# A change to a kernel

A Trainium2 kernel in Tile. Each change is traced through the code before it is run; then its result is given, and at the end why.

## The inputs

From the reference program:

~~~python
D_MODEL = 2048
BATCH = 1
SEQ = 256
DEPTH = 2
HEAD_DIM = 128
D_MIX = D_MODEL
N_HEADS_A = 10
N_HEADS_B = 6
N_HEADS_C = 8
N_HEADS_D = 8
IDX_HEADS = 16
IDX_DIM = 64
TOPK_MAX = 256
DILATED = ((128, 1), (512, 4), (2048, 16))
BLOCK = 128
ROPE_THETA = 10000.0
EPS = 1e-6
A_Q = N_HEADS_A * HEAD_DIM
IDX_Q = IDX_HEADS * IDX_DIM
B_W = N_HEADS_B * HEAD_DIM
C_W = N_HEADS_C * HEAD_DIM
D_W = N_HEADS_D * HEAD_DIM
SPLIT0 = (A_Q, HEAD_DIM, HEAD_DIM, IDX_Q, IDX_DIM, IDX_HEADS, B_W, B_W, B_W, D_MIX)
SPLIT1 = (C_W, C_W, C_W, D_W, D_W, D_W, N_HEADS_D, D_MIX)
IN0 = sum(SPLIT0)
IN1 = sum(SPLIT1)
F32 = jnp.float32
DEPTH_2 = 1
GDN_HEADS = 8
GDN_HEAD_DIM = 128
GDN_WIDTH = GDN_HEADS * GDN_HEAD_DIM
GDN_CONV = 4
GDN_CHUNK = 64
RWKV_HEAD_DIM = 64
RWKV_HEADS = 16
RWKV_WIDTH = RWKV_HEADS * RWKV_HEAD_DIM
RWKV_DECAY_LORA = 96
RWKV_ICLR_LORA = 96
RWKV_SHIFT_COLS = 3 * RWKV_WIDTH + RWKV_DECAY_LORA + RWKV_ICLR_LORA
RWKV_LN_EPS = 64e-5
S5_GROUP = 16
S5_WIDTH = 1024
def setup_inputs(seed=0):
    out = dict(first_inputs(seed))
    for name, value in second_inputs(seed + 1).items():
        if name != "x":
            out[name + "_2"] = value
    return out
def setup_inputs(seed=0):
    import zlib
    import numpy as np
    out = dict(_drawn_inputs(seed))
    spreads = {}
    factors = {}
    for name, (base, spread) in spreads.items():
        noise = np.random.default_rng([zlib.crc32(name.encode()), seed]).standard_normal(out[name].shape)
        drawn = base * np.exp(spread * noise) if base else spread * noise
        out[name] = __import__('jax').numpy.asarray(drawn.astype(out[name].dtype))
    for name, factor in factors.items():
        out[name] = (out[name] * factor).astype(out[name].dtype)
    return out
~~~

## The kernel

This version passes the check below. Parts that the changes do not touch are left out, as marked.

~~~python
from contextlib import ExitStack
import numpy as np
import concourse.bass as bass
import concourse.tile as tile
from concourse import mybir
from concourse.masks import make_identity
F32 = mybir.dt.float32
F32R = mybir.dt.float32r
AF = mybir.ActivationFunctionType
ALU = mybir.AluOpType
AX = mybir.AxisListType
PSUM = bass.MemoryType.PSUM
DRAM = bass.MemoryType.DRAM
D = 2048
S = 256
KT = 16
EPS = 1e-6
NEG = -1.0e30
MARK = -3.0e38
LAT = dict(small=12.0, turn=2.5, bc=8.5, fd=10.0, fb=1.2, fh=0.8, z=0.3, sm=8.85, pt=1.42, st=6.0, ix=0.55, top=9.0, s5=11.0, inv=34.0, pr=1.3,
           prz=1.6, feat=15.0, prod=2.2, c1=1.25, c3=1.3, gn=11.0, sc=6.5, conv=22.5, ln=4.1, rw=2.3, rb=9.0, gp=1.0,
           kt=1.0, gu=3.25, gc=1.3, gR=1.5, go=1.0, gg=7.2)
class Flow:
    def __init__(self, K, gen, ring):
        self.K, self.gen, self.ring, self.turn = K, gen, ring, 0
        self.ready, self.done, self.count = K.clock, False, 0
    def step(self):
        K = self.K
        keep = K.ring, K.turn
        K.ring, K.turn = self.ring, self.turn
# ... lines 31 to 40 left out
        K.ring, K.turn = keep
class Parts(tuple):
    def __new__(cls, both):
        self = super().__new__(cls, (both[:, :, 0], both[:, :, 1]))
        self.both = both
        return self
class Ker:
# ... lines 48 to 50 left out
        self.after = self.hook = lambda: None
        self.ahead, self.order = lambda kc: None, []
        self.pc = self.pool("const", 1)
# ... lines 54 to 59 left out
        self.pd = self.pool("dr", 1, space=DRAM)
        self.consts()
    def pool(self, name, bufs, es=None, **k):
        return (es or self.es).enter_context(self.tc.tile_pool(name=name, bufs=bufs, **k))
    def t(self, pool, shape, tag, dt=F32, **k):
        self.n += 1
        return pool.tile(list(shape), dt, tag=tag, name=f"{tag}_{self.n}", **k)
    def ps(self):
        i = self.ring[self.turn % len(self.ring)]
        self.turn += 1
        return self.t(self.pm[i], [128, 512], f"ps{i}")
    def drain(self, f, count=1 << 30):
        while not f.done and f.count < count:
            f.step()
    def dbg(self, name, ap):
        if name in self.a:
            self.nc.sync.dma_start(self.a[name], ap)
    def cload(self, name, shape=None, src=None):
        t = self.t(self.pc, shape or self.a[name].shape, name)
        self.nc.scalar.dma_start(t, src if src is not None else self.a[name])
        return t
    def consts(self):
        nc = self.nc
        self.ident = self.t(self.pc, [128, 128], "ident")
        make_identity(nc, self.ident)
        self.ones = self.t(self.pc, [128, 128], "ones")
        nc.gpsimd.memset(self.ones, 1.0)
        self.mhalf = self.t(self.pc, [128, 64], "mhalf")
        nc.gpsimd.memset(self.mhalf, -0.5)
        with self.tc.high_priority(offset=40000):
            warm = self.t(self.pc, [128, 1], "warm")
            self.act(warm, self.mhalf[:, 0:1], AF.Tanh)
            self.dummies(self.ident, 8)
    def dummies(self, m, n):
        p = self.t(self.pm[1], [128, 512], "ps1")
        for _ in range(n):
            self.nc.tensor.matmul(p[:, 0:128], self.ident, m, start=True, stop=True)
    def tt(self, out, a, b, op, eng=None):
        return (eng or self.nc.vector).tensor_tensor(out=out, in0=a, in1=b, op=op)
    def stt(self, out, a, s, b, op0, op1, **k):
        return self.nc.vector.scalar_tensor_tensor(out=out, in0=a, scalar=s, in1=b, op0=op0, op1=op1, **k)
    def ts(self, out, a, s1, s2, op0, op1=None, eng=None, **k):
        e = eng or self.nc.vector
        if op1 is None:
            return e.tensor_scalar(out=out, in0=a, scalar1=s1, scalar2=None, op0=op0, **k)
        return e.tensor_scalar(out=out, in0=a, scalar1=s1, scalar2=s2, op0=op0, op1=op1, **k)
    def act(self, out, a, f, **k):
        return self.nc.scalar.activation(out=out, in_=a, func=f, **k)
    def mm(self, out, l, r, st=True, sp=True, **k):
        n = int(np.prod(r.shape[1:])) / 2.4
        self.clock += n if r.dtype == F32R else 4 * n * l.shape[0] / 128
        i = self.nc.tensor.matmul(out, l, r, start=st, stop=sp, **k)
        self.last = i.ins
        return i
    def tr(self, out, a):
        self.clock += 4 * a.shape[0] / 2.4
        return self.nc.tensor.transpose(out, a, self.ident)
    def flow(self, gen, ring):
        f = Flow(self, gen, ring)
        self.flows.append(f)
        return f
    def tick(self):
        for f in list(self.flows):
            while not f.done and f.ready <= self.clock:
                f.step()
    def rsqrt(self, out, a, n):
        self.nc.gpsimd.tensor_tensor(out=out, in0=a, in1=self.mhalf[:, 0:n], op=ALU.pow)
    def split(self, h, l, src, scale=None):
        if scale is None:
            i = self.nc.scalar.copy(h, src)
            j = self.tt(l, src, h.bitcast(F32), ALU.subtract)
        else:
            i = self.act(h, src, AF.Copy, scale=scale)
            j = self.stt(l, src, scale, h.bitcast(F32), ALU.mult, ALU.subtract)
        return [i.ins, j.ins]
    def linked(self):
        es = ExitStack()
        for i in self.order:
            es.enter_context(self.tc.issue_after(i))
        return es
    KC = 2
    HP, HPE = 5000, 4600
    def weights(self, w, blocks, nk=KT, pool=None, KC=KC):
        runs, off = [], 0
        for c0, n in [r for b in blocks for r in (b if isinstance(b, list) else [b])]:
            if runs and runs[-1][0] + runs[-1][1] == c0:
                runs[-1][1] += n
            else:
                runs.append([c0, n, off])
            off += n
        for kc in range(0, nk, KC):
          self.ahead(kc)
          with self.tc.high_priority(offset=self.HP), self.linked():
            raw = self.t(self.pw, [128, KC, off], "raw", bufs=6)
            for c0, n, o in runs:
                d = self.nc.sync.dma_start(
                    raw[:, :, o:o + n],
                    w[kc * 128:(kc + KC) * 128, c0:c0 + n].rearrange("(k p) c -> p k c", p=128))
            h, l = (self.t(pool or self.pw, [128, KC, off], tag, F32R, bufs=8 if pool else 3) for tag in ("wh", "wl"))
            i = self.split(h, l, raw)
            self.lastw = i[1]
          if self.order:
              self.order = [d.ins] + i
          yield kc, h, l
    def projW(self, w, blocks, x, evac, nk=KT, need=None):
        xh, xl = x
        pt = self.t(self.pp, [128, 4, S], "pj")
        for kc, h, l in self.weights(w, blocks, nk):
            for k in range(self.KC):
                kk = kc + k
                o = 0
                for b, blk in enumerate(blocks):
                    n = sum(r[1] for r in blk) if isinstance(blk, list) else blk[1]
                    wh, wl = h[:, k, o:o + n], l[:, k, o:o + n]
                    st = kk == 0 and b % 2 == 0
                    sp = kk == nk - 1
                    kw = dict(skip_group_check=True)
                    self.mm(pt[0:n, b], wh, xh[:, kk], st, False, **kw)
                    self.mm(pt[0:n, b], wh, xl[:, kk], False, False, **kw)
                    self.mm(pt[0:n, b], wl, xh[:, kk], False, sp, **kw)
                    o += n
                    self.tick()
        if self.must is not None:
            self.drain(self.must)
        if need is not None:
            need()
        with self.tc.high_priority(offset=self.HPE):
            evac(pt)
        self.after()
    def projW2(self, w, blocks, x, evac, dst, need=None):
        for o in range(0, len(blocks), 2):
            pt = self.t(self.pp, [128, 2, 2, S], "pj")
            for kc, h, l in self.weights(w, blocks[o:o + 2], KC=4):
                for k in range(4):
                    kk = kc + k
                    for b in range(2):
                        bs = slice(b * 128, b * 128 + 128)
                        self.mm(pt[:, b].rearrange("p a s -> p (a s)"), h[:, k, bs],
                                x.both[:, kk].rearrange("p a s -> p (a s)"), kk == 0, False)
                        self.mm(pt[:, b, 0], l[:, k, bs], x[0][:, kk], False, kk == KT - 1)
                        self.tick()
            if o == 0:
                e = dst()
            with self.tc.high_priority(offset=self.HPE):
                self.nc.scalar.copy(e[:, o:o + 2], pt[:, :, 1])
                self.tt(e[:, o:o + 2], pt[:, :, 0], e[:, o:o + 2], ALU.add)
        if self.must is not None:
            self.drain(self.must)
        if need is not None:
            need()
        with self.tc.high_priority(offset=self.HPE):
            evac(e)
        self.after()
    def projT(self, w, c0, n, x, evac, nk=KT):
        xh, xl = x
        pt = self.t(self.pp, [128, 2, 512], "pj")
        for kc, h, l in self.weights(w, [(c0, n)], nk):
            for k in range(self.KC):
                kk = kc + k
                for t in range(2):
                    ts = slice(t * 128, t * 128 + 128)
                    st, sp = kk == 0, kk == nk - 1
                    self.mm(pt[:, t, 0:n], xh[:, kk, ts], h[:, k, 0:n], st, False)
                    self.mm(pt[:, t, 0:n], xh[:, kk, ts], l[:, k, 0:n], False, False)
                    self.mm(pt[:, t, 0:n], xl[:, kk, ts], h[:, k, 0:n], False, sp)
                    self.tick()
        if self.must is not None:
            self.drain(self.must)
        with self.tc.high_priority(offset=self.HPE):
            evac(pt)
        self.after()
    def projT2(self, w, c0, n, x, evac, pool):
        xh, xl = x
        parts = list(self.weights(w, [(c0, n)], pool=pool))
        for t in range(2):
            ts = slice(t * 128, t * 128 + 128)
            pt = self.t(self.pp, [128, 2, 512], "pj")[:, 0]
            for kc, h, l in parts:
                for k in range(self.KC):
                    kk = kc + k
                    st, sp = kk == 0, kk == KT - 1
                    self.mm(pt[:, 0:n], xh[:, kk, ts], h[:, k, 0:n], st, False)
                    self.mm(pt[:, 0:n], xh[:, kk, ts], l[:, k, 0:n], False, False)
                    self.mm(pt[:, 0:n], xl[:, kk, ts], h[:, k, 0:n], False, sp)
            evac(t, pt)
    def squares(self, xg, g, ss):
        for t in range(2):
            junk = self.t(self.pwk, [128, 512], "junk", bufs=2)
            self.act(junk, xg[:, t], AF.Square, accum_out=ss[:, t, g:g + 1])
    def feed(self, xg, g, x, nw, ss=None):
        if ss is not None:
            self.squares(xg, g, ss)
        for k2 in range(0, 4, 2):
            pt = self.ps().rearrange("p (k s) -> p k s", k=2)
            for k in range(2):
                for t in range(2):
                    self.tr(pt[:, k, t * 128:t * 128 + 128], xg[:, t, (k2 + k) * 128:(k2 + k) * 128 + 128])
            for k in range(2):
                kk = 4 * g + k2 + k
                i = self.split(x[0][:, kk], x[1][:, kk], pt[:, k], nw if isinstance(nw, float) else nw[:, kk:kk + 1])
        return i
    def rstd(self, ss, name, n=D, r=None):
        s1 = self.t(self.pc, [128, 2], name + "s")
        self.nc.vector.tensor_reduce(out=s1, in_=ss, axis=AX.X, op=ALU.add)
        self.ts(s1, s1, 1.0 / n, EPS, ALU.mult, ALU.add)
        r = self.t(self.pc, [128, 2], name) if r is None else r
        self.rsqrt(r, s1, 2)
        return r
    def bcast(self, r, name, o=None):
        o = self.t(self.pc, [128, S], name) if o is None else o
        def steps():
            dgs = []
            for t in range(2):
                dgs.append(self.t(self.pc, [128, 128], "dg", bufs=2))
                self.ts(dgs[t], self.ident, r[:, t:t + 1], None, ALU.mult)
            yield LAT["bc"]
            p = self.ps()
            for t in range(2):
                self.mm(p[:, t * 128:t * 128 + 128], self.ones, dgs[t])
            self.nc.scalar.copy(o, p[:, 0:S])
        self.must = self.flow(steps(), (0, 0, 0, 1))
        return o
    def xtiles(self, tag, pool=None):
        return Parts(self.t(pool or self.px, [128, KT, 2, S], tag, F32R))
    def rope(self, out, pt, nb, hd, C, T, rows=128):
        half = hd // 2
        A = self.t(self.pwk, [128, 4, S], "ropeA", bufs=2)
        B = self.t(self.pwk, [128, 4, S], "ropeB", bufs=2)
        bc = lambda ap, n: ap.unsqueeze(1).to_broadcast([n, nb, S])
        self.tt(A[0:rows, 0:nb], pt[0:rows, 0:nb], bc(C[0:rows], rows), ALU.mult)
        for p in range(0, rows, hd):
            lo, hi = slice(p, p + half), slice(p + half, p + hd)
            self.tt(B[lo, 0:nb], pt[hi, 0:nb], bc(T[hi], half), ALU.mult)
            self.tt(B[hi, 0:nb], pt[lo, 0:nb], bc(T[lo], half), ALU.mult)
        self.tt(out, A[0:rows, 0:nb], B[0:rows, 0:nb], ALU.add)
    def softmax_pair(self, q, ks, vs, bias, scale):
        nc = self.nc
        PT = [None, None]
# ... lines 298 to 301 left out
        for t in range(2):
            nk = 128 * (t + 1)
            z = self.ps()
            for j in range(2):
                self.mm(z[:, j * nk:(j + 1) * nk], q[:, j, t * 128:t * 128 + 128], ks[j][:, 0:nk])
            zb = self.t(self.pwk, [128, 2, 256], "zb", bufs=3)
            c = 2 * t
            for j in range(2):
                nc.vector.tensor_tensor_reduce(
                    out=zb[:, j, 0:nk], in0=z[:, j * nk:(j + 1) * nk], in1=bias(t, j), op0=ALU.add, op1=ALU.max,
                    scale=1.0, scalar=NEG * 4, accum_out=mx[:, c + j:c + j + 1])
            self.ts(mx[:, c:c + 2], mx[:, c:c + 2], -scale, None, ALU.mult)
            for j in range(2):
                self.act(zb[:, j, 0:nk], zb[:, j, 0:nk], AF.Exp, scale=scale, bias=mx[:, c + j:c + j + 1],
                         accum_out=sm[:, c + j:c + j + 1])
            nc.vector.reciprocal(ri[:, c:c + 2], sm[:, c:c + 2])
            for j in range(2):
                self.ts(zb[:, j, 0:nk], zb[:, j, 0:nk], ri[:, c + j:c + j + 1], None, ALU.mult)
# ... lines 320 to 323 left out
    def pv(self, q, p, vs, last):
        l1 = last
        PT = []
# ... lines 327 to 346 left out
        yield
    def gate_proj(self, w, c0, x, y, rbc, yo, need):
        def evac(g):
            def f(pt):
                gt = pt
                th = self.t(self.pwk, [128, 4, S], "ropeB", bufs=self.gb)
                self.tt(gt, pt, rbc.unsqueeze(1).to_broadcast([128, 4, S]), ALU.mult)
                self.act(th, gt, AF.Tanh, scale=0.5)
                self.stt(gt, th, 1.0, gt, ALU.add, ALU.mult)
                sl = slice(4 * g, 4 * g + 4)
                self.tt(gt, gt, y[:, sl], ALU.mult)
                self.split(yo[0][:, sl], yo[1][:, sl], gt, 0.5)
            return f
# ... lines 360 to 362 left out
    def out_proj(self, w, yo, xsrc, xdst, x, nw, ss):
        nc = self.nc
        for g in range(4):
            def evac(pt, g=g):
                xg = self.t(self.pwk, [128, 2, 512], "xg", bufs=2)
                sl = slice(g * 512, g * 512 + 512)
                nc.sync.dma_start(xg, xsrc[:, sl].rearrange("(t p) c -> p t c", p=128))
                self.tt(xg, pt, xg, ALU.add)
                nc.sync.dma_start(xdst[:, sl].rearrange("(t p) c -> p t c", p=128), xg)
                self.feed(xg, g, x, nw, ss)
            self.projT(w, g * 512, 512, yo, evac)
# ... lines 374 to 377 left out
        K.pwk, K.gb = K.pool("evenw", 2, es), 2
# ... lines 379 to 394 left out
        def ev_iq(pt, g):
            if g == 0:
                K.tt(rp, rp, rbc.unsqueeze(1).to_broadcast([128, 4, S]), ALU.mult)
            K.rope(iq[:, 4 * g:4 * g + 4], pt, 4, 64, C2, T2)
        def ev_small(pt):
            K.rope(ka.unsqueeze(1), pt[:, 0:1], 1, 128, C1, T1)
            K.tt(vaT, pt[:, 1], rbc, ALU.mult)
            K.rope(ik[0:64].unsqueeze(1), pt[:, 2:3], 1, 64, C2, T2, rows=64)
            nc.vector.tensor_copy(ik[64:128], ik[0:64])
            K.tt(iwz[0:16], pt[64:80, 2], rbc[64:80], ALU.mult)
        def turn_small():
            yield LAT["small"]
            p = K.ps()
            for t in range(2):
                K.mm(p[:, t * 16:t * 16 + 16], iwz[:, t * 128:t * 128 + 128], K.ident[:, 0:16])
                K.tr(p[:, 256 + t * 128:384 + t * 128], vaT[:, t * 128:t * 128 + 128])
            nc.vector.tensor_copy(iw, p[:, 0:32].rearrange("p (t c) -> p t c", t=2))
            nc.scalar.copy(va, p[:, 256:512].rearrange("p (t c) -> p t c", t=2))
# ... lines 413 to 466 left out
        for dst, o, c0 in ((y, 10, 2640), (kb, 0, 3408)):
# ... lines 468 to 471 left out
            def ev_v(pt, g=g):
                for t in range(2):
                    K.act(vb[:, t, g * 384:g * 384 + 384], pt[:, t, 0:384], AF.Copy, scale=r[:, t:t + 1])
            K.projT(w, 4176 + g * 384, 384, x, ev_v)
        have += [kb, vb]
        K.yt = yo()
        K.gate_proj(w, 4944, x, y, rbc, K.yt, lambda g: K.drain(fl, 2 * g + 2))
        K.drain(fl)
def odd_layer(K, x, rbc, r, yo):
    nc, a = K.nc, K.a
    with ExitStack() as es:
        pl = K.pool("odd", 1, es)
        K.pwk, K.gb = K.pool("oddw", 2, es), 1
# ... lines 485 to 494 left out
        scale = 128 ** -0.5
        def qk(c0, dst):
            for g in range(2):
                K.projW2(w, [(c0 + (4 * g + b) * 128, 128) for b in range(4)], x,
                         lambda pt: K.tt(pt, pt, rbc.unsqueeze(1).to_broadcast([128, 4, S]), ALU.mult),
                         lambda: dst[:, 4 * g:4 * g + 4])
# ... lines 501 to 505 left out
            def ev_c(pt, g=g):
                for t in range(2):
                    K.act(vc[:, t, g * 512:g * 512 + 512], pt[:, t], AF.Copy, scale=r[:, t:t + 1])
# ... lines 509 to 542 left out
            def ev_d(pt, g=g):
                for t in range(2):
                    K.act(vd[:, t, g * 344:g * 344 + 344], pt[:, t, 0:344], AF.Copy, scale=r[:, t:t + 1])
# ... lines 546 to 586 left out
        K.yt = yo()
        K.gate_proj(w, 6152, x, y, rbc, K.yt, lambda g: K.drain(fl, 2 * g - 2))
        K.drain(fl)
def first_block(K):
# ... lines 591 to 596 left out
    py = K.pool("y0", 1, ey)
    def spare(p):
        t = K.t(p, [128, 8192], "y")
        return t[:, 0:4096], t[:, 4096:8192]
    T = {}
    xall, scr = spare(py)
    xgs = [xall[:, 1024 * g:1024 * g + 1024].rearrange("p (t c) -> p t c", t=2) for g in range(4)]
    with K.tc.high_priority(offset=20000):
# ... lines 605 to 628 left out
    K.ahead = ahead
    def hooks():
        ha, hb = spare(py)
        T.update(s5_params(K, ha, hb))
        yield
    rot0 = hooks()
    K.hook = lambda: next(rot0, None)
# ... lines 636 to 640 left out
        K.pwk = K.pool("out0", 2, es)
# ... lines 642 to 649 left out
    K.after = lambda: [next(rot) for _ in range(next(many, 0))]
    odd_layer(K, xt1, rb1, r1, lambda: K.xtiles("y", py1))
    K.close_y = ey.close
    return x1, K.yt, T, prm
MAGIC = 12582912.0
TWO_PI = (6.28125, 0.0019340515136718750, 1.2516975402832031e-06, 4.1206960786332465e-10)
def s5_params(K, ha, hb):
    nc, a = K.nc, K.a
    T = {"b": K.t(K.pd, [8, 128, 4, 256], "s5b"), "c": K.t(K.pd, [8, 128, 256], "s5c"),
# ... lines 659 to 673 left out
    B = hb[0:64, 2048:4096]
# ... lines 675 to 702 left out
    K.act(tn, x, AF.Tanh, scale=0.5)
# ... lines 704 to 715 left out
    K.act(ck, r8, AF.Sin, scale=0.5)
# ... lines 717 to 762 left out
    X = hb[:, 0:2048].rearrange("p (k r j c) -> p k r j c", k=8, r=2, j=2)
# ... lines 764 to 772 left out
        st = st2[(k // 2 + 3) % 5]
# ... lines 774 to 776 left out
def s5_rotations(K, T, ha, hb):
# ... lines 778 to 781 left out
    for k in range(8):
# ... lines 783 to 785 left out
        for b in (0, 2):
            PQ = K.t(K.pw, [128, 2, 512], "raw", bufs=6).rearrange("p a (b r m) -> p a b r m", b=2, r=2)
            P, Q = PQ[:, 0], PQ[:, 1]
# ... lines 789 to 800 left out
    def __getitem__(self, i):
        if isinstance(i, tuple):
            v = list.__getitem__(self, i[1])
            return v[(i[0],) + i[2:]] if len(i) > 2 else v[i[0]]
        return list.__getitem__(self, i)
class Block2:
    def __init__(self, K, x, r, rbc, es):
        self.K, self.x, self.r, self.rbc = K, x, r, rbc
        self.nc, self.a = K.nc, K.a
        self.w = K.a["w_in_2"][0]
        self.po = K.pool("outs", 1, es)
        self.pe = K.pool("evac", 4, es)
        self.o = [None] * 3
        self.nq, self.sums = 0, False
        self.rb4 = rbc.unsqueeze(1).to_broadcast([128, 4, S])
    def out(self, i):
        self.o[i] = self.K.t(self.po, [128, 8, S], f"o{i}")
    def groups(self, c0, n):
        return [[(c0 + (4 * g + b) * 128, 128) for b in range(4)] for g in range(n // 4)]
    def s5_u(self):
        K = self.K
# ... lines 822 to 825 left out
            def evac(pt, g=g):
                sl = slice(4 * g, 4 * g + 4)
                K.tt(pt, pt, self.rb4, ALU.mult)
                h, l = (K.t(self.pe, [128, 4, S], "ev", F32R) for _ in range(2))
                K.split(h, l, u[:, sl])
                for y, t in enumerate((h, l)):
                    for i in range(4):
                        self.nc.sync.dma_start(self.ud[sl, i, y].rearrange("k r s -> r k s"),
                                               t.bitcast(F32)[32 * i:32 * i + 32])
            K.projW2(self.w, blocks, self.x, evac, lambda: u[:, 4 * g:4 * g + 4])
    def s5(self, pl, T, prm):
        K, nc = self.K, self.nc
        u = self.o[2]
        n = lambda tag="s5w", dt=F32: K.t(pl, [128, 2, S], tag, dt, bufs={"s5w": 2, "s5x": 4}.get(tag, 1))
        def operands(k, i):
            rb, b = n("s5r"), n("bt", F32R)
            nc.sync.dma_start(rb, T["b"][k, :, i:i + 2])
            nc.scalar.copy(b, rb)
            ru, u = n("s5r"), n("us", F32R)
            for x in (0, 64):
                nc.sync.dma_start(ru[x:x + 64], self.ud[k, i:i + 2].rearrange("i y r s -> (y r) i s"))
            nc.scalar.copy(u, ru)
            return b, u
        for k in range(8):
            ct = K.t(pl, [128, 2, 128], "ct")
            nc.sync.dma_start(ct, T["c"][k].rearrange("p (a c) -> p a c", a=2))
            X = []
# ... lines 853 to 855 left out
            for i in range(4):
# ... lines 857 to 865 left out
                A, B = n(), n()
# ... lines 867 to 874 left out
                Q = B
                A, B = n("s5x"), A
# ... lines 877 to 905 left out
    def s5_glu(self, prm):
        K = self.K
        y = self.o[2]
        for g in range(2):
            def evac(pt, g=g):
                th = K.t(self.pe, [128, 4, S], "ev")
                for b in range(4):
                    K.act(th[:, b], pt[:, b], AF.Tanh, scale=0.5, bias=prm["glubh"][:, 4 * g + b:4 * g + b + 1])
                sl = slice(4 * g, 4 * g + 4)
                K.stt(y[:, sl], th, 1.0, y[:, sl], ALU.add, ALU.mult)
            K.projW(self.a["s5_glu_w_2"][0], [((4 * g + b) * 128, 128) for b in range(4)], self.g2, evac, nk=8)
    def rwkv_feats(self, pl, prm, C):
        K, nc, a = self.K, self.nc, self.a
        f = K.t(K.pd, [24, 128, S], "rf")
        wl, al = K.t(pl, [96, S], "wl"), K.t(pl, [96, S], "al")
        baz = K.t(pl, [128, S], "baz")
        nc.gpsimd.memset(baz, 0.0)
        def staged():
            fp = K.t(self.pe, [128, 4, S + 1], "ev")
            nc.gpsimd.memset(fp[:, :, 0:1], 0.0)
            return fp
        def ev_l(pt):
            fp = staged()
            K.tt(fp[0:96, 0:2, 1:S + 1], pt[0:96, 0:2], self.rbc[0:96].unsqueeze(1).to_broadcast([96, 2, S]), ALU.mult)
            K.tt(baz[0:16], pt[96:112, 0], self.rbc[96:112], ALU.mult)
            tm = K.t(self.pe, [128, 4, S], "ev")
            for b, dst in ((0, wl), (1, al)):
                K.act(tm[0:96, b], fp[0:96, b, 1:S + 1], AF.Copy, scale=prm["omul"][0:96, b:b + 1])
                K.stt(dst, fp[0:96, b, 0:S], prm["mul"][0:96, b:b + 1], tm[0:96, b], ALU.mult, ALU.add)
            K.act(wl, wl, AF.Tanh)
        K.projW(self.w, [[(7184, 96), (4096, 16)], [(7280, 96)]], self.x, ev_l)
        def evac(fp, blks, norms=None):
            K.tt(fp[:, :, 1:S + 1], fp[:, :, 1:S + 1], self.rb4, ALU.mult)
            tm = K.t(self.pe, [128, 4, S], "ev")
            for b, c in enumerate(blks):
                K.act(tm[:, b], fp[:, b, 1:S + 1], AF.Copy, scale=prm["omu"][:, c:c + 1])
                K.stt(tm[:, b], fp[:, b, 0:S], prm["mu"][:, c:c + 1], tm[:, b], ALU.mult, ALU.add)
            if norms is not None:
                for b, c in enumerate(blks):
                    K.act(fp[:, b, 0:S], tm[:, b], AF.Square, scale=prm["kk"][:, c - 8:c - 7])
                    K.mm(norms[32 * b:32 * b + 32, 0:S], C["hsel"], fp[:, b, 0:S])
            for b in (0, 2):
                nc.sync.dma_start(f[blks[b]:blks[b] + 2].rearrange("b p s -> p b s"), tm[:, b:b + 2])
        def proj(blks, norms=None):
            fp = []
            def dst():
                fp.append(staged())
                return fp[0][:, :, 1:S + 1]
            K.projW2(self.w, [(4112 + 128 * c, 128) for c in blks], self.x, lambda pt: evac(fp[0], blks, norms), dst)
        rn = K.t(pl, [128, 2, S], "rn")
        p = K.ps().rearrange("p (g s) -> p g s", g=2)
        for g in range(2):
            proj(tuple(range(8 + 4 * g, 12 + 4 * g)), p[:, g])
        K.act(rn, p, AF.Ln, bias=C["eps"])
        K.act(rn, rn, AF.Exp, scale=-0.5)
        return f, wl, al, baz, rn, lambda q: proj((2 * q, 2 * q + 1, 16 + 2 * q, 17 + 2 * q))
    def images(self, pl):
        K, nc = self.K, self.nc
        z = K.t(pl, [128, 2048], "G8")[:, 0:520]
        nc.gpsimd.memset(z, 0.0)
        self.uim, self.dim_ = [], []
        for i in range(2):
            self.uim.append(K.t(K.pd, [16 * 4160], f"uim{i}"))
            self.dim_.append(K.t(K.pd, [16 * 4160], f"dim{i}"))
            nc.scalar.dma_start(self.dim_[i].rearrange("(p c) -> p c", p=128), z)
    def inverse64(self, pl, usrc, C, turn, n=8):
        K, nc = self.K, self.nc
# ... lines 973 to 979 left out
        LB = K.t(pl, [np_, 272], "LB")
# ... lines 981 to 987 left out
        for m in (2, 4, 8):
# ... lines 989 to 991 left out
            T = b4[0:np_, 272:272 + n_ * m * m].rearrange("q (p i j) -> q p i j", p=n_, i=m)
# ... lines 993 to 1022 left out
        def prod(l, r):
            p = K.ps()
            pv = p.rearrange("p (n s) -> p n s", s=64)
            for i in range(n):
                for d in range(2):
                    rows = slice(64 * d, 64 * d + 64)
                    K.mm(pv[rows, i], l[rows, i], r[rows, i])
            return pv
# ... lines 1031 to 1037 left out
        AT = K.t(pl, [128, n, 64], "AT")
# ... lines 1039 to 1041 left out
    def rwkv(self, pl, q, f, wl, al, rn, prm, C):
        K, nc = self.K, self.nc
# ... lines 1044 to 1053 left out
        bonw = K.t(pl, [128, 2, 128], "bonw")
# ... lines 1055 to 1057 left out
        cv = lambda ap: ap.rearrange("p i (c t) -> p i c t", c=4)
        def lora(u, src, bias):
            p = K.ps()
            o = d4[:, u]
            for i in range(2):
                K.mm(p[:, i * S:i * S + S], up[:, u, i * 128:i * 128 + 128], src)
                K.act(o[:, i], p[:, i * S:i * S + S], AF.Tanh, scale=0.5, bias=col(bias, i))
            return o
# ... lines 1066 to 1073 left out
        c0 = float(-0.5 * np.exp(-0.5))
# ... lines 1075 to 1082 left out
        K.act(E2, cum, AF.Exp, scale=-1.0)
        K.ts(aa, aa, 0.5, 0.5, ALU.mult, ALU.add)
        e4 = w4("e4")
        kk, k2 = e4[:, 0], e4[:, 1]
# ... lines 1087 to 1090 left out
        KR, BK = G8[:, 0], G8[:, 1]
# ... lines 1092 to 1110 left out
        W = K.t(self.po, [128, 4, 4, 128], "o0")
        E = K.t(pl, [128, 4, 4, 128], "E8")
        U = K.t(pl, [128, 8, 64], "h2")
        ST = K.t(pl, [128, 4, 4, 64], "a4")
        PC = K.t(pl, [64, 4, 4], "PC")
# ... lines 1116 to 1146 left out
        AT = yield from self.inverse64(pl, lambda d, rows: U[rows], C, q)
        G8 = K.t(pl, [128, 2048], "G8")
        part = lambda o, w=256: G8[:, o:o + w].rearrange("p (h s) -> p h s", s=64)
        Y = G8[:, 0:512].rearrange("p (c h s) -> p c h s", c=2, h=4)
# ... lines 1151 to 1201 left out
    def gdn_qkv(self, dst, which):
        K = self.K
        for g, blocks in enumerate(self.groups(0, 24)):
            if g not in which:
                continue
            def evac(pt, g=g):
                K.tt(pt, pt, self.rb4, ALU.mult)
                self.nc.sync.dma_start(dst[4 * g:4 * g + 4].rearrange("b p s -> p b s"), pt)
            K.projW2(self.w, blocks, self.x, evac, lambda: K.t(self.pe, [128, 4, S], "ev"))
            self.nq = g + 1
    def gdn_scalars(self, pl, baz, C):
        K, nc, a = self.K, self.nc, self.a
# ... lines 1214 to 1225 left out
        K.act(y, y, AF.Exp, scale=-1.0)
        K.act(y, y, AF.Ln, bias=K.ones[:, 0:1])
# ... lines 1228 to 1248 left out
    def gdn(self, pl, hf, src, sc, prm, C):
        K, nc = self.K, self.nc
# ... lines 1251 to 1253 left out
        KQ = K.t(pl, [128, 4, 2, 2, 128], "E8")
# ... lines 1255 to 1289 left out
        RW = K.t(pl, [128, 2, 2, 4], "RW")
# ... lines 1291 to 1307 left out
        RB = K.t(pl, [128, 2, 4, S], "G8")
        nc.sync.dma_start(RB.rearrange("p k h s -> p (k h s)"),
                          drw.rearrange("r s -> (r s)").partition_broadcast(128))
        for kind in range(2):
            rv = RB[:, kind].rearrange("p h (c t) -> p (h c) t", c=2)
            K.tt(rv, rv, C["gm"][:, kind * 128:kind * 128 + 128].unsqueeze(1).to_broadcast([128, 8, 128]), ALU.add)
        for h in range(4):
            for c in range(2):
                e = RB[:, :, h, c * 128:c * 128 + 128]
                K.act(e, e, AF.Exp, bias=cb[:, c, h:h + 1])
        yield LAT["rb"]
        for h in range(4):
# ... lines 1320 to 1325 left out
        UA = RB
        uu = UA[:, 0].rearrange("p h (c t) -> p (h c) t", c=2)
        AT = yield from self.inverse64(pl, lambda d, rows: uu[rows, :, 64 * d:64 * d + 64], C, hf)
# ... lines 1329 to 1331 left out
        for c in range(2):
            p = K.ps()
            for h in range(4):
                K.tr(pv4(p)[:, h], vf[:, h, c * 128:c * 128 + 128])
            K.tt(Vt[:, c], pv4(p), b4(bn[:, c, hs]), ALU.mult)
            yield 0.5
        Kt = K.t(pl, [128, 4, 128], "f2")
        p = K.ps()
        for h in range(4):
            K.tr(pv4(p)[:, h], KQ[:, h, 0, 0])
        K.tt(Kt, pv4(p), b4(kd), ALU.mult)
        yield LAT["kt"]
# ... lines 1344 to 1349 left out
        for c in range(2):
            R = Vt[:, c]
# ... lines 1352 to 1360 left out
            for h in range(4):
                K.mm(pv4(p)[lo, h], AT[lo, 2 * h + c], R[lo, h])
            nc.scalar.copy(vn[lo], pv4(p)[lo])
            yield LAT["gc"]
            p = K.ps()
            for h in range(4):
                K.mm(pv4(p)[hi, h], uu[lo, 2 * h + c, 64:128], vn[lo, h])
            K.tt(R[hi], pv4(p)[hi], R[hi], ALU.add)
            yield LAT["gR"]
            p = K.ps()
            for h in range(4):
                K.mm(pv4(p)[hi, h], AT[hi, 2 * h + c], R[hi, h])
            nc.scalar.copy(vn[hi], pv4(p)[hi])
            yield LAT["gc"]
            if c == 0:
                p = K.ps()
                for h in range(4):
                    K.mm(pv4(p)[:, h], Kt[:, h], vn[:, h])
                nc.scalar.copy(Sm, pv4(p))
            po = K.ps()
            for h in range(4):
                K.mm(pv4(po)[:, h], UA[:, 1, h, c * 128:c * 128 + 128], vn[:, h])
            if c == 0:
                nc.scalar.copy(og, pv4(po))
            else:
                p = K.ps()
                for h in range(4):
                    K.mm(pv4(p)[:, h], KQ[:, h, 1, 1], Sm[:, h])
                K.tt(og, pv4(p), b4(eR[:, 1]), ALU.mult)
                K.tt(og, pv4(po), og, ALU.add)
            yield LAT["go"]
            osq = c4[:, 1]
            ss, rs = K.t(pl, [128, 4], "gss"), K.t(pl, [128, 4], "grs")
            for h in range(4):
                K.act(osq[:, h], og[:, h], AF.Square, accum_out=ss[:, h:h + 1])
            K.ts(ss, ss, 1.0 / 128, EPS, ALU.mult, ALU.add)
            K.rsqrt(rs, ss, 4)
            K.tt(og, og, b4(rs), ALU.mult)
            yield LAT["gg"]
            p = K.ps()
            for h in range(4):
                K.tr(pv4(p)[:, h], og[:, h])
            K.act(self.o[0][:, hs, c * 128:c * 128 + 128], pv4(p), AF.Copy, scale=prm["gnw"])
    def gates(self, groups, dst):
        K, nc = self.K, self.nc
        bias = self.a["gate_b_2"][0].rearrange("n c -> (n c)")
        for gi in groups:
            def evac(pt, gi=gi):
                e = K.t(self.pe, [128, 2, 512], "ev")
                gb = K.t(self.pe, [128, 2, 512], "ev")[:, 0]
                nc.sync.dma_start(gb, bias[gi * 512:gi * 512 + 512].partition_broadcast(128))
                for t in range(2):
                    K.stt(e[:, t], pt[:, t], self.r[:, t:t + 1], gb, ALU.mult, ALU.add)
                K.act(e, e, AF.Tanh, scale=0.5)
                nc.sync.dma_start(dst[gi], e)
            K.projT(self.w, 10448 + gi * 512, 512, self.x, evac)
    def z_gate(self, pl, i, c0, factor, need=None):
        K = self.K
        oh, ol = (K.t(pl, [128, 8, S], tag, F32R) for tag in ("E8", "G8"))
        for g, blocks in enumerate(self.groups(c0, 8)):
            def evac(pt, g=g):
                sl = slice(4 * g, 4 * g + 4)
                z = pt
                th = K.t(self.pe, [128, 4, S], "ev")
                K.tt(z, pt, self.rb4, ALU.mult)
                K.act(th, z, AF.Tanh, scale=0.5)
                K.stt(z, th, 1.0, z, ALU.add, ALU.mult)
                K.tt(z, z, self.o[i][:, sl], ALU.mult)
                K.split(oh[:, sl], ol[:, sl], z, factor)
            K.projW2(self.w, blocks, self.x, evac, lambda: K.t(self.pe, [128, 4, S], "ev"),
                     need=need and (lambda g=g: need(g)))
        return oh, ol
    def branch(self, n, o2, gd, acc, m=None):
        K, nc = self.K, self.nc
        for g in range(4):
            def evac(pt, g=g):
                th = K.t(self.pe, [128, 2, 512], "ev")
                nc.sync.dma_start(th, gd[4 * n + g])
                K.stt(th, th, 1.0, pt, ALU.add, ALU.mult)
                if self.sums:
                    sm = K.t(self.pe, [128, 2, 512], "ev")
                    nc.sync.dma_start(sm, acc[g])
                    K.tt(th, th, sm, ALU.add)
                if m is None:
                    nc.sync.dma_start(acc[g], th)
                else:
                    K.feed(th, g, m, 0.5)
            K.projT(self.a["w_branch_2"][0, n], g * 512, 512, o2, evac, nk=8)
        self.sums = True
def load_params(K, rows, name, pool, dma, t=None, order=None):
    nc = K.nc
    t = K.t(pool, [128, 128], "prow") if t is None else t
    o = 0
    where = {}
    for key, ap, n in rows:
        d = dma(t[o:o + n], ap)
        if order is not None:
            order.append(d.ins)
        where[key] = (o, n)
        o += n
    p = K.ps()
    nc.tensor.transpose(p[:, 0:o], t[0:o], K.ident[0:o, 0:o])
    c = K.t(K.pc, [128, o], name + "c")
    nc.vector.tensor_copy(c, p[:, 0:o])
    return {key: c[:, w:w + n] for key, (w, n) in where.items()}
def params(K):
    with ExitStack() as es:
        return params_(K, K.pool("prows", 3, es))
def params_(K, pool):
    a, nc = K.a, K.nc
    rw = lambda ap: ap.rearrange("(b p) -> b p", p=128)
    prm = load_params(K, [("norm1", rw(a["norm1"]), 16),
                          ("norm2", rw(a["norm_w_2"][0]), 16), ("mu", rw(a["rwkv_mu_2"][0, 0:3072]), 24),
                          ("w0h", rw(a["rwkv_w0_2"][0]), 8), ("a0h", rw(a["rwkv_a0_2"][0]), 8),
                          ("kk", rw(a["rwkv_k_k_2"][0]), 8), ("ka", rw(a["rwkv_k_a_2"][0]), 8)], "pa", pool, nc.gpsimd.dma_start)
    prm.update(load_params(K, [("lnxw", rw(a["rwkv_lnx_w_2"][0]), 8), ("lnxb", rw(a["rwkv_lnx_b_2"][0]), 8),
                               ("rk", rw(a["rwkv_r_k_2"][0].rearrange("h n -> (h n)")), 8),
# ... lines 1478 to 1480 left out
    for h in ("w0h", "a0h", "glubh"):
        K.ts(prm[h], prm[h], 0.5, None, ALU.mult)
    prm["omu"] = K.t(K.pc, [128, 24], "omu")
    K.ts(prm["omu"], prm["mu"], -1.0, 1.0, ALU.mult, ALU.add)
    prm["oka"] = K.t(K.pc, [128, 8], "oka")
    K.ts(prm["oka"], prm["ka"], -1.0, 1.0, ALU.mult, ALU.add)
    prm["mul"], prm["omul"] = K.t(K.pc, [96, 2], "mul"), K.t(K.pc, [96, 2], "omul")
    nc.scalar.dma_start(prm["mul"], a["rwkv_mu_2"][0, 3072:3264].rearrange("(b p) -> p b", p=96))
    K.ts(prm["omul"], prm["mul"], -1.0, 1.0, ALU.mult, ALU.add)
    return prm
def block2_consts(K, pl, prm):
    nc, a = K.nc, K.a
    pk = K.t(pl, [128, a["c_pack"].shape[1]], "cpack")
    nc.sync.dma_start(pk, a["c_pack"])
    C = {}
    o = 0
    for name, n in PACK:
        C[name] = pk[:, o:o + n]
        o += n
    return C
PACK = [("ms", 64), ("mi", 64), ("off", 64), ("hsel", 32), ("blk1", 128), ("hot", 64), ("gm", 256),
        ("tri", 128), ("rsel", 256), ("rmask", 256), ("eps", 1), ("eps4", 1)]
def second_block(K, x1, yt, w_out1, T, prm):
    nc, a = K.nc, K.a
    es = K.es
    xt = K.xtiles("x")
    x2u = K.t(K.pd, [S, D], "x2u")
    ssA, ssB = K.t(K.pc, [128, 2, 4], "ssA"), K.t(K.pc, [128, 2, 4], "ssB")
    with ExitStack() as e2:
        K.pwk = K.pool("out1", 2, e2)
        for g in range(4):
            def evac(pt, g=g):
                sl = slice(g * 512, g * 512 + 512)
                xg = K.t(K.pwk, [128, 2, 512], "xg", bufs=2)
                xw = K.t(K.pwk, [128, 2, 512], "xw", bufs=2)
                gf = K.t(K.pwk, [128, 512], "gf", bufs=2)
                nc.sync.dma_start(gf, a["norm_f"][sl].partition_broadcast(128))
                nc.sync.dma_start(xg, x1[:, sl].rearrange("(t p) c -> p t c", p=128))
                if pt is not None:
                    K.tt(xg, pt, xg, ALU.add)
                K.tt(xw, xg, gf.unsqueeze(1).to_broadcast([128, 2, 512]), ALU.mult)
                nc.sync.dma_start(x2u[:, sl].rearrange("(t p) c -> p t c", p=128), xw)
                for t in range(2):
                    junk = K.t(K.pwk, [128, 512], "junk", bufs=2)
                    K.act(junk, xg[:, t], AF.Square, accum_out=ssA[:, t, g:g + 1])
                K.feed(xw, g, xt, prm["norm2"], ssB)
            if yt is None:
                evac(None)
            else:
                K.projT(w_out1, g * 512, 512, yt, evac)
        rf = K.rstd(ssA, "rf")
        s1 = K.t(K.pc, [128, 2], "s1b")
        nc.vector.tensor_reduce(out=s1, in_=ssB, axis=AX.X, op=ALU.add)
        K.tt(s1, s1, rf, ALU.mult)
        K.tt(s1, s1, rf, ALU.mult)
        K.ts(s1, s1, 1.0 / D, EPS, ALU.mult, ALU.add)
        r2 = K.t(K.pc, [128, 2], "r2")
        K.rsqrt(r2, s1, 2)
        K.tt(r2, r2, rf, ALU.mult)
        rbc = K.bcast(r2, "rb")
    K.close_y()
    with ExitStack() as e2:
        gd = K.t(K.pd, [12, 128, 2, 512], "gates")
        with ExitStack() as e3:
            B = Block2(K, xt, r2, rbc, e3)
            pcn = K.pool("b2c", 1, e3)
            C = block2_consts(K, pcn, prm)
            pr = K.pool("rec", 1, e3)
            B.images(pr)
            e4 = ExitStack()
            ps5 = K.pool("s5", 1, e4)
            f, wl, al, baz, rn, feats = B.rwkv_feats(pcn, prm, C)
            B.out(1)
            gq = K.t(K.pd, [24, 128, S], "gqkv")
            feats(0)
            nf, nr = [1], [0]
            def chains():
                for q in range(4):
                    while nf[0] <= q:
                        yield 1.0
                    yield from B.rwkv(pr, q, f, wl, al, rn, prm, C)
                    nr[0] += 1
                B.out(0)
                sc = yield from B.gdn_scalars(pcn, baz, C)
                while B.nq < 6:
                    yield 1.0
                for hf in range(2):
                    yield from B.gdn(pr, hf, gq, sc, prm, C)
                    yield
            main = K.flow(chains(), (0,))
            B.s5_u()
            side = K.flow(B.s5(ps5, T, prm), (1,))
            for q in range(1, 4):
                feats(q)
                nf[0] = q + 1
            for g in range(6):
                B.gdn_qkv(gq, (g,))
            B.gates((0, 1, 2, 4, 5, 6, 8, 9, 10), gd)
            K.drain(side)
            B.s5_glu(prm)
            for i, n in enumerate(("d_o0", "d_o1", "d_o2")):
                if n in a:
                    nc.sync.dma_start(a[n].rearrange("b p s -> p b s"), B.o[i])
            e4.close()
            pz = K.pool("zs", 1, e3)
            acc = K.t(K.pd, [4, 128, 2, 512], "acc")
            o2 = B.z_gate(pz, 2, 9424, 0.125)
            B.gates((11,), gd)
            B.branch(2, o2, gd, acc)
            while nr[0] < 4:
                main.step()
            o2 = B.z_gate(pz, 1, 7376, 0.5)
# ... lines 1593 to 1600 left out
        fin = K.t(pz, [128, 2, D], "fin")
        ssC = K.t(K.pc, [128, 2, 4], "ssC")
        out = a["out"].rearrange("b s d -> (b s) d")
        def operands(g):
            sl = slice(g * 512, g * 512 + 512)
            xg = K.t(pz, [128, 2, 512], "xg", bufs=2)
            gf = K.t(pz, [128, 512], "gf", bufs=2)
            nc.sync.dma_start(gf, a["final_norm_w_2"][sl].partition_broadcast(128))
            nc.sync.dma_start(xg, x2u[:, sl].rearrange("(t p) c -> p t c", p=128))
            return sl, xg, gf
        def rows(t, pt, g, sl, xg):
            K.stt(xg[:, t], xg[:, t], rf[:, t:t + 1], pt, ALU.mult, ALU.add)
            junk = K.t(pz, [128, 512], "junk", bufs=2)
            K.act(junk, xg[:, t], AF.Square, accum_out=ssC[:, t, g:g + 1])
        for g in range(3):
            def evac(pt, g=g):
                sl, xg, gf = operands(g)
                for t in range(2):
                    rows(t, pt[:, t], g, sl, xg)
                K.tt(fin[:, :, sl], xg, gf.unsqueeze(1).to_broadcast([128, 2, 512]), ALU.mult)
            K.projT(a["w_out_2"][0], g * 512, 512, m, evac)
        sl, xg, gf = operands(3)
        def last(t, pt):
            rows(t, pt, 3, sl, xg)
            s1, r3 = K.t(K.pc, [128, 1], f"r3s{t}"), K.t(K.pc, [128, 1], f"r3{t}")
            nc.vector.tensor_reduce(out=s1, in_=ssC[:, t], axis=AX.X, op=ALU.add)
            K.ts(s1, s1, 1.0 / D, EPS, ALU.mult, ALU.add)
            K.rsqrt(r3, s1, 1)
            K.tt(fin[:, t, sl], xg[:, t], gf, ALU.mult)
            for h in range(2):
                hs = slice(h * 1024, h * 1024 + 1024)
                K.ts(fin[:, t, hs][:, 0:512], fin[:, t, hs][:, 0:512], r3, None, ALU.mult)
                K.act(fin[:, t, hs][:, 512:1024], fin[:, t, hs][:, 512:1024], AF.Copy, scale=r3)
                nc.sync.dma_start(out[t * 128:t * 128 + 128, hs], fin[:, t, hs])
        K.projT2(a["w_out_2"][0], 1536, 512, m, last, K.pool("hold", 1, e2))
def body(tc, a):
    with ExitStack() as es:
        K = Ker(tc, a, es)
        x1, yt, T, prm = first_block(K)
        second_block(K, x1, yt, a["w_out1"], T, prm)
def const_arrays():
# ... lines 1642 to 1645 left out
    for hd in (128, 64):
        half = hd // 2
        inv = f(10000.0) ** (-np.arange(half, dtype=f) / f(half))
        ang = (pos[:, None] * inv[None, :].astype(f)).astype(f).astype(np.float64)
        co, si = np.cos(ang).T, np.sin(ang).T
        n = 128 // half
        rp.append(np.concatenate([co] * n, 0))
        rp.append(np.concatenate([si, -si] * (n // 2), 0))
    c["c_rope"] = np.stack(rp).astype(f)
# ... lines 1655 to 1686 left out
_INS = ["x", "norm0", "w_in0", "w_out0", "norm1", "w_in1", "b_f1", "w_out1", "norm_f", "norm_w_2", "w_in_2",
# ... lines 1688 to 1691 left out
def kernel(**inputs):
# ... lines 1693 to 1698 left out
    for n, v in given.items():
        arrays[f"in_{n}_dram"] = v
        a[n] = nc.dram_tensor(f"in_{n}_dram", v.shape, mybir.dt.from_np(v.dtype), kind="ExternalInput").ap()
    a["out"] = nc.dram_tensor("out_0_dram", (1, S, D), F32, kind="ExternalOutput").ap()
# ... lines 1703 to 1707 left out
~~~

## The check

Each version is built for the chip and then run in the instruction-level simulator with its race detector on. The run must end, and the outputs must be finite and agree with the reference within bounds. A version can fail by a data race, a semaphore race, a deadlock, NaN or inf, wrong values, a read of memory that it has not written, or a refusal by the build. The simulator fills memory that was never written with NaN and refuses most reads of bytes that still belong to an earlier tile. Tile gives a tile its slot at its first write; tiles of one tag take their slots in the order in which the code first writes them, while other ready work may be reordered; a deadlock over slots is found when the kernel is built.

## Change 1, to the kernel above

~~~diff
--- before.py
+++ after.py
@@ -210,15 +210,18 @@
         with self.tc.high_priority(offset=self.HPE):
             evac(e)
         self.after()
-    def projT(self, w, c0, n, x, evac, nk=KT):
+    def projT(self, w, c0, n, x, evac, nk=KT, bias=None):
         xh, xl = x
         pt = self.t(self.pp, [128, 2, 512], "pj")
+        if bias is not None:
+            for t in range(2):
+                self.mm(pt[:, t, 0:n], bias[0][t], bias[1], True, False)
         for kc, h, l in self.weights(w, [(c0, n)], nk):
             for k in range(self.KC):
                 kk = kc + k
                 for t in range(2):
                     ts = slice(t * 128, t * 128 + 128)
-                    st, sp = kk == 0, kk == nk - 1
+                    st, sp = kk == 0 and bias is None, kk == nk - 1
                     self.mm(pt[:, t, 0:n], xh[:, kk, ts], h[:, k, 0:n], st, False)
                     self.mm(pt[:, t, 0:n], xh[:, kk, ts], l[:, k, 0:n], False, False)
                     self.mm(pt[:, t, 0:n], xl[:, kk, ts], h[:, k, 0:n], False, sp)
@@ -1401,19 +1404,40 @@
             for h in range(4):
                 K.tr(pv4(p)[:, h], og[:, h])
             K.act(self.o[0][:, hs, c * 128:c * 128 + 128], pv4(p), AF.Copy, scale=prm["gnw"])
+    def gate_bias(self):
+        K, nc = self.K, self.nc
+        self.gbr = K.t(K.pd, [12, 3, 512], "gbr")
+        b = K.t(self.pe, [128, 2, 512], "ev")[0:12, 0]
+        nc.sync.dma_start(b, self.a["gate_b_2"][0].rearrange("n (q c) -> (n q) c", c=512))
+        bp = K.t(self.pe, [128, 2, 512], "ev", F32R)[0:12]
+        K.split(bp[:, 0], bp[:, 1], b)
+        for i, part in enumerate((0, 0, 1)):
+            nc.sync.dma_start(self.gbr[:, i], bp[:, part].bitcast(F32))
+        inv, h, c = K.t(K.pc, [128, 2], "rinv"), K.t(K.pc, [128, 2, 2], "rinvp", F32R), K.t(K.pc, [128, 2, 3], "rinvc")
+        nc.vector.reciprocal(inv, self.r)
+        K.split(h[:, 0], h[:, 1], inv)
+        for i, part in enumerate((0, 1, 0)):
+            nc.vector.tensor_copy(c[:, :, i], h[:, part].bitcast(F32))
+        p = K.ps()
+        self.rdiv = []
+        for t in range(2):
+            K.tr(p[0:3, 128 * t:128 * t + 128], c[:, t])
+            self.rdiv.append(K.t(K.pc, [128, 128], "dg", F32R, bufs=2)[0:3])
+            nc.scalar.copy(self.rdiv[t], p[0:3, 128 * t:128 * t + 128])
+        self.rhalf = K.t(K.pc, [128, 2], "rhalf")
+        K.ts(self.rhalf, self.r, 0.5, None, ALU.mult)
     def gates(self, groups, dst):
         K, nc = self.K, self.nc
-        bias = self.a["gate_b_2"][0].rearrange("n c -> (n c)")
         for gi in groups:
+            with K.tc.high_priority(offset=K.HP):
+                gb = K.t(self.pe, [128, 2, 512], "ev")[0:3, 0]
+                nc.sync.dma_start(gb, self.gbr[gi])
             def evac(pt, gi=gi):
                 e = K.t(self.pe, [128, 2, 512], "ev")
-                gb = K.t(self.pe, [128, 2, 512], "ev")[:, 0]
-                nc.sync.dma_start(gb, bias[gi * 512:gi * 512 + 512].partition_broadcast(128))
                 for t in range(2):
-                    K.stt(e[:, t], pt[:, t], self.r[:, t:t + 1], gb, ALU.mult, ALU.add)
-                K.act(e, e, AF.Tanh, scale=0.5)
+                    K.act(e[:, t], pt[:, t], AF.Tanh, scale=self.rhalf[:, t:t + 1])
                 nc.sync.dma_start(dst[gi], e)
-            K.projT(self.w, 10448 + gi * 512, 512, self.x, evac)
+            K.projT(self.w, 10448 + gi * 512, 512, self.x, evac, bias=(self.rdiv, gb.bitcast(F32R)))
     def z_gate(self, pl, i, c0, factor, need=None):
         K = self.K
         oh, ol = (K.t(pl, [128, 8, S], tag, F32R) for tag in ("E8", "G8"))
@@ -1553,6 +1577,7 @@
             B.out(1)
             gq = K.t(K.pd, [24, 128, S], "gqkv")
             feats(0)
+            B.gate_bias()
             nf, nr = [1], [0]
             def chains():
                 for q in range(4):
~~~

### Trace

1. The diff, hunk by hunk.
 - `projT` gains `bias=None`. With a bias, two matmuls with start True go into `pt[:, t, 0:n]` (tag "pj", [128, 2, 512] fp32, 4096 bytes, one 2 KiB bank per t), and `st` becomes False throughout.
 - `gate_bias` is new. It uses a DRAM tile `gbr` [12, 3, 512], two "ev" tiles, const tags "rinv", "rinvp", "rinvc", "rhalf", two "dg" tiles in F32R, and one `ps` bank.
 - `gates` drops the broadcast bias load and the `stt`. It loads `gb` (rows 0 to 2 of an F32 "ev" tile) from `gbr[gi]`, evacuates with Tanh using `scale=self.rhalf[:, t:t + 1]`, and passes `gb.bitcast(F32R)` to `projT`.
 - `second_block` calls `B.gate_bias()` after `feats(0)`.

2. Algebra. The old result is tanh(0.5·(r·P + b)). The new bank holds P + b/r, scaled by r/2, which is the same value. The rows of `rdiv` come from `c` columns (0, 1, 0), so hi, lo, hi. The rows of `gbr` come from (0, 0, 1), so hi, hi, lo. The sum is hi·hi + lo·hi + hi·lo, the same three products that `projT` uses for weights. Only lo·lo is lost, so the values agree.

3. Shapes in `gate_bias`. The old code indexes the flattened bias at `gi * 512` with gi up to 11, so it holds 12·512 values, and "(n q) c" with c=512 gives [12, 512] in the same order; row gi matches the old slice. `b` is [12, 512], and `bp` [12, 2, 512] is filled by `K.split` on both halves. `gbr[:, i]` is written for i = 0, 1, 2, so every `gbr[gi]` of [3, 512] has a writer. The DMAs out are F32 to F32 through `bitcast(F32)`, so no cast is asked of the sync queue.

4. The reciprocal path. `inv` is [128, 2], and `h[:, 0]` and `h[:, 1]` are [128, 2], both written by `split`. `c[:, :, i]` for i = 0, 1, 2 fills [128, 2, 3]. `K.tr(p[0:3, ...], c[:, t])` has K=128, three stationary columns and a 128-column identity, giving [3, 128]. Input and PSUM output are both F32. For t=0 columns 0:128 are written and copied, for t=1 columns 128:256. Does the second transpose harm the first? It may clear has_written bits in the bank; the Trainium skill's "PSUM — Partial Sum Buffer" says bits are cleared, not data. The copy to `rdiv[t]` is by ScalarE with an F32R output, so `rdiv` is rounded at its producer.

5. Is "dg" safe for a long-lived tile with bufs=2? The printed user is `bcast`, whose last printed call is `K.bcast(r2, "rb")`. It sets `must`, and the first `projW` of `rwkv_feats` runs `self.drain(self.must)` before its evacuation. So both older "dg" tiles are consumed in code before `gate_bias` takes them. Both new ones are held at least until `B.gates((11,), gd)`. No printed later line asks for "dg"; some lines of `second_block` and `gdn_scalars` are left out and are not guessed at.

6. The accumulation group. At the first trip kk=0, `kk == 0 and bias is None` is False, so the three products add onto the bias. A middle trip, kk=7, passes False and False. At kk=15 the last product has stop True. Each t has its own bank, and the bias matmul writes all 512 columns on all 128 partitions with start set, so no stale bit survives. Branch, output and other `projT` callers leave `bias` as None, and `st` is unchanged for them.

7. Slots of "ev" (four). The order in `gates` is gb0, e0, gb1, e1, and so on. gb0 is freed after two bias matmuls, e0 after its store. gb1 is first written after e0, which needs group 0 complete. Group 0 depends on nothing from group 1. Could the bias matmul of group 1 hold PE against group 0? Its `pj` tile is a later one, and its operand wait lies only on earlier work, so no cycle appears; at most time is lost. The fifth tile e2 takes the slot of gb0, long released. The high priority on the load does not change first-write order within the tag.

8. Who orders `gbr`? It is a tracked DRAM tile, so its three writes precede each `gbr[gi]` read through generated semaphores. Removing the old block removes the wait of `stt` on the bias DMA; the new wait is that of the bias matmul on `gb`. The evacuation reads `pt` after `sp`, and `rhalf` is written once beforehand.

9. Space. The new const tags hold 8, 16, 24 and 8 bytes per partition; "dg" keeps 512 bytes per tile. `b`, `bp` and `gb` reuse "ev" slots. Growth is small and the total cannot be formed from the printed lines.

10. Engine legality of operands. ScalarE reads PSUM and writes SBUF in the evacuation, and a [128, 1] scale pointer is an allowed operand. The matmul takes `rdiv[t]` [3, 128] and `gb` [3, 512], both starting at partition 0.

11. The producer of `gb`. The question is whether an F32R operand may be memory that only an F32 DMA wrote. The printed kernel answers by its pattern. Weights are loaded into `raw` (F32), and `split` writes `wh` and `wl` as F32R tiles. `xtiles` are F32R tiles written by `split`. In `s5`, `ru` is loaded from `self.ud`, which `s5_u` filled from `h` and `l`, already F32R values. Yet `nc.scalar.copy(u, ru)` follows, writing an F32R tile of the same shape.

12. That copy changes no number and costs ScalarE time, so it makes sense only if an F32R operand must come from an instruction that writes F32R. Elsewhere a bitcast goes only from F32R to F32. The new `gb.bitcast(F32R)` goes the other way, over bytes that a sync DMA wrote as F32. The skill's "DMA: Bandwidth & Descriptors" adds that an F32R destination of a DMA counts as a cast, so a plain sync load does not count as rounding. The skill does not state the producer rule itself; this finding is an inference from step 11.

13. If no such rule is applied, the bits in `gb` are already rounded, since `bp` was written as F32R and copied bitwise, so the product would be right.

14. Weighing. Arithmetic, initialisation, slots and ordering all close. The one place where the code leaves the printed kernel's discipline is the F32R view of a DMA-written F32 tile. If refused, it is refused at build on every schedule, before any simulated step. The forecast is a refusal by the build, with a pass close behind.

Verdict before the run: the build refuses it (chance of passing: 42 in 100).

### Result

The version passed the check. It also gave the right result on a Trainium2 chip.

## Why change 1 passed

A near version deadlocked:

~~~text
DeadlockException: Deadlock detected!
Tile s5tb_1794_11023 (needed by I-11024, InstDMACopy from kernel.py::867) is waiting for a slot of tag 's5tb' of pool 's5' (bufs=2); all of that tag's slots are held by s5tb_1749_10727, s5tb_1772_10853.
Tile ct_1848_11356 (needed by I-11357, InstDMACopy from kernel.py::854) is waiting for a slot of tag 'ct' of pool 's5' (bufs=1); all of that tag's slots are held by ct_1734_10645.
Tile o0_1939_11829 (needed by I-11834, InstMemset from kernel.py::1119) is waiting for a slot of tag 'o0' of pool 'outs' (bufs=1); all of that tag's slots are held by o0_1688_10344.
[cut]
~~~

From that version to this one:

~~~diff
--- before.py
+++ after.py
@@ -1574,9 +1574,9 @@
             e4 = ExitStack()
             ps5 = K.pool("s5", 1, e4)
-            B.gate_bias()
             f, wl, al, baz, rn, feats = B.rwkv_feats(pcn, prm, C)
             B.out(1)
             gq = K.t(K.pd, [24, 128, S], "gqkv")
             feats(0)
+            B.gate_bias()
             nf, nr = [1], [0]
             def chains():
~~~

The easiest break is the shared tag "dg" (bufs=2). `gate_bias` puts both `rdiv` tiles there, and their last reader is the bias matmul of the last `gates` call. `bcast` needs two "dg" tiles as well, but only inside `steps()`: `flow` merely appends the generator, so `K.bcast(r2, "rb")` has taken no slot when it returns.

In this version `rwkv_feats` runs first. Its `projW` reaches `self.drain(self.must)` before `evac(pt)`, so the broadcast takes its "dg" tiles first. The two matmuls that read them are then already in the code, and `rdiv` gets the slots afterwards.

In the near version `gate_bias` comes first. Then `rdiv` holds both slots, and the broadcast waits for the last gate group. That group lies behind projections whose evacuations read `rbc`, which is a circle.

The printed part of the message names waits on "s5tb", "ct" and "o0", not "dg". Those are likely downstream waits, but the moved `B.gate_bias()` is the only difference.

The deciding rule, that slots go in first-write order within a tag and a circle is found at build, comes from the statement of the check. The near version produced no program.

The trace in hindsight. Steps 11, 12 and 14 went wrong. They read `nc.scalar.copy(u, ru)` as proof that an F32R operand must be written by an F32R instruction, so that `gb.bitcast(F32R)` would be refused. That was inferred from a habit. The neighbouring `nc.scalar.copy(b, rb)` has the same pattern. The build accepted the view.

Step 12 also leaned on the DMA page's remark about float32r destinations. Here `gb` is F32 on both ends of its load, so the remark does not apply. Step 13 had the better argument: `bp` is F32R, written by `K.split`, and its bits travel unchanged through `gbr`.

Step 7 miscounts: the order is gb0, e0, gb1, e1, so the fifth tile is gb2, not e2; the conclusion stands.

Step 5 visited the real risk and closed it with `self.drain(self.must)`, but the weighing did not name it.

To carry over. When a change parks long-lived tiles in a tag shared with a lazily stepped generator, check that the generator's own tiles of that tag are requested earlier in code, and name the drain that forces it. Do not infer a build refusal from a copy that the kernel happens to make.
